# Moving the rotary query sums and the sample-query copies for head pairs 1 to 3 of the prompt attention phase from VectorE to GpSimd

A Trainium2 kernel in raw Bass, reviewed for correctness before it was run.

## The reference

~~~python
import math
import jax, jax.numpy as jnp
from jax import lax
import numpy as np
D_MODEL = 1024
BATCH = 1
SEQ = 1024
DEPTH = 2
DEC_BATCH = 8
DEC_SEQ = 1
PAST_LEN = 8192
PAGE_SIZE = 128
D_MIX = D_MODEL
S5_WIDTH = D_MIX // 4
S5_GROUP = 16
S5_GROUPS = S5_WIDTH // S5_GROUP
S5_STATE = 64
S5_DT_MIN = 1e-3
S5_DT_MAX = 1e-1
MLA_HEADS = 8
MLA_NOPE = 64
MLA_ROPE = 32
MLA_V = 64
MLA_WIDTH = MLA_HEADS * MLA_V
MLA_Q_LORA = D_MODEL // 4
MLA_KV_LORA = D_MODEL // 8
MLA_SCALE = (MLA_NOPE + MLA_ROPE) ** -0.5
ROPE_THETA = 10000.0
GLA_HEADS = 4
GLA_WIDTH = D_MIX - S5_WIDTH - MLA_WIDTH
GLA_DV = GLA_WIDTH // GLA_HEADS
GLA_DK = GLA_DV // 2
GLA_GATE_RANK = 16
GLA_GATE_NORM = 16.0
GLA_CHUNK = 64
D_FF = 11 * D_MODEL // 4
CONV_W = 3
QBLOCK = 128
RMS_EPS = 1e-6
NEG_INF = -1e30
IN_SPLITS = (S5_WIDTH, MLA_Q_LORA, MLA_KV_LORA, MLA_ROPE, GLA_HEADS * GLA_DK, GLA_HEADS * GLA_DK, GLA_WIDTH, GLA_GATE_RANK, GLA_WIDTH)
D_IN = sum(IN_SPLITS)
kernel_name = 'hymba_style_s5_mla_gla_convglu_step'
def _rmsnorm(x, g):
    x32 = x.astype(jnp.float32)
    y = x32 * lax.rsqrt(jnp.mean(x32 * x32, axis=-1, keepdims=True) + RMS_EPS)
    return (y * g.astype(jnp.float32)).astype(x.dtype)
def _rope(x, pos):
    half = MLA_ROPE // 2
    inv = ROPE_THETA ** (-jnp.arange(half, dtype=jnp.float32) / half)
    ang = pos.astype(jnp.float32)[:, None] * inv[None, :]
    cos = jnp.cos(ang)[None, :, None, :]
    sin = jnp.sin(ang)[None, :, None, :]
    x32 = x.astype(jnp.float32)
    x1, x2 = x32[..., :half], x32[..., half:]
    return jnp.concatenate([x1 * cos - x2 * sin, x1 * sin + x2 * cos], axis=-1).astype(x.dtype)
def _s5_combine(e1, e2):
    a1, b1 = e1
    a2, b2 = e2
    return a1 * a2, a2 * b1 + b2
def _s5_mixer(u, h0, a_re, a_im, log_dt, b_re, b_im, c_re, c_im, d, w_glu, b_glu):
    bsz, s = u.shape[:2]
    u32 = u.astype(jnp.float32).reshape(bsz, s, S5_GROUPS, S5_GROUP)
    lam = lax.complex(a_re.astype(jnp.float32), a_im.astype(jnp.float32))
    dt = jnp.exp(log_dt.astype(jnp.float32))[:, None]
    a_bar = jnp.exp(lam * dt)
    b_c = lax.complex(b_re.astype(jnp.float32), b_im.astype(jnp.float32))
    b_bar = ((a_bar - 1.0) / lam)[..., None] * b_c
    bu = jnp.einsum('bsgc,gpc->bsgp', u32.astype(jnp.complex64), b_bar)
    bu = bu.at[:, 0].add(a_bar[None] * h0)
    a_seq = jnp.broadcast_to(a_bar, bu.shape)
    _, h = lax.associative_scan(_s5_combine, (a_seq, bu), axis=1)
    c_c = lax.complex(c_re.astype(jnp.float32), c_im.astype(jnp.float32))
    y = jnp.real(jnp.einsum('bsgp,gcp->bsgc', h, c_c)) + d.astype(jnp.float32).reshape(S5_GROUPS, S5_GROUP) * u32
    y = jax.nn.gelu(y.reshape(bsz, s, S5_WIDTH))
    out = y * jax.nn.sigmoid(y @ w_glu.astype(jnp.float32) + b_glu.astype(jnp.float32))
    return out.astype(u.dtype), h[:, -1]
def _attn_block(q_lat, q_pe, q_pos, ckv, kpe, k_pos):
    s = (jnp.einsum('bqhl,bkl->bhqk', q_lat, ckv, preferred_element_type=jnp.float32)
         + jnp.einsum('bqhr,bkr->bhqk', q_pe, kpe, preferred_element_type=jnp.float32))
    mask = (k_pos[None, :] <= q_pos[:, None])[None, None]
    s = jnp.where(mask, s * MLA_SCALE, NEG_INF)
    p = jax.nn.softmax(s, axis=-1).astype(ckv.dtype)
    return jnp.einsum('bhqk,bkl->bqhl', p, ckv)
def _mla_attend(q_lat, q_pe, q_pos, ckv, kpe, k_pos):
    bsz, sq, h, l = q_lat.shape
    if sq > QBLOCK and sq % QBLOCK == 0:
        nb = sq // QBLOCK
        qb = q_lat.reshape(bsz, nb, QBLOCK, h, l).swapaxes(0, 1)
        pb = q_pe.reshape(bsz, nb, QBLOCK, h, MLA_ROPE).swapaxes(0, 1)
        posb = q_pos.reshape(nb, QBLOCK)
        out = lax.map(lambda a: _attn_block(a[0], a[1], a[2], ckv, kpe, k_pos), (qb, pb, posb))
        return out.swapaxes(0, 1).reshape(bsz, sq, h, l)
    return _attn_block(q_lat, q_pe, q_pos, ckv, kpe, k_pos)
def _mla_mixer(cq, ckv_raw, kpe_raw, pos, past, q_norm_g, w_qb, kv_norm_g, w_uk, w_uv):
    bsz, s = cq.shape[:2]
    q = (_rmsnorm(cq, q_norm_g) @ w_qb).reshape(bsz, s, MLA_HEADS, MLA_NOPE + MLA_ROPE)
    q_lat = jnp.einsum('bshn,lhn->bshl', q[..., :MLA_NOPE], w_uk)
    q_pe = _rope(q[..., MLA_NOPE:], pos)
    ckv = _rmsnorm(ckv_raw, kv_norm_g)
    kpe = _rope(kpe_raw[:, :, None, :], pos)[:, :, 0]
    if past is None:
        keys_ckv, keys_kpe, k_pos = ckv, kpe, pos
    else:
        past_ckv, past_kpe, past_pos = past
        keys_ckv = jnp.concatenate([past_ckv.astype(ckv.dtype), ckv], axis=1)
        keys_kpe = jnp.concatenate([past_kpe.astype(kpe.dtype), kpe], axis=1)
        k_pos = jnp.concatenate([past_pos, pos])
    o_lat = _mla_attend(q_lat, q_pe, pos, keys_ckv, keys_kpe, k_pos)
    o = jnp.einsum('bshl,lhv->bshv', o_lat, w_uv).reshape(bsz, s, MLA_WIDTH)
    return o, ckv, kpe
def _gla_chunked(q, k, v, logg, s0):
    bsz, s, h, dk = q.shape
    dv = v.shape[-1]
    c = math.gcd(s, GLA_CHUNK)
    n = s // c
    q = q.reshape(bsz, n, c, h, dk)
    k = k.reshape(bsz, n, c, h, dk)
    v = v.reshape(bsz, n, c, h, dv)
    b = jnp.cumsum(logg.reshape(bsz, n, c, h, dk), axis=2)
    b_last = b[:, :, -1:]
    qe = q * jnp.exp(b)
    ke = k * jnp.exp(-b)
    causal = jnp.tril(jnp.ones((c, c), dtype=bool))
    att = jnp.where(causal, jnp.einsum('bnihd,bnjhd->bnhij', qe, ke), 0.0)
    o_intra = jnp.einsum('bnhij,bnjhv->bnihv', att, v)
    u = jnp.einsum('bnjhd,bnjhv->bnhdv', k * jnp.exp(b_last - b), v)
    decay = jnp.exp(b_last[:, :, 0])
    def step(state, xs):
        dec, uc = xs
        return dec[..., None] * state + uc, state
    s_fin, s_prev = lax.scan(step, s0, (jnp.moveaxis(decay, 1, 0), jnp.moveaxis(u, 1, 0)))
    o_inter = jnp.einsum('bnihd,nbhdv->bnihv', qe, s_prev)
    return (o_intra + o_inter).reshape(bsz, s, h, dv), s_fin
def _gla_mixer(gq, gk, gv, glow, gr, s0, w_gate, b_gate, norm_g):
    bsz, s = gq.shape[:2]
    logg = jax.nn.log_sigmoid((glow @ w_gate + b_gate).astype(jnp.float32)) / GLA_GATE_NORM
    q = gq.astype(jnp.float32).reshape(bsz, s, GLA_HEADS, GLA_DK) * (GLA_DK ** -0.5)
    k = gk.astype(jnp.float32).reshape(bsz, s, GLA_HEADS, GLA_DK)
    v = gv.astype(jnp.float32).reshape(bsz, s, GLA_HEADS, GLA_DV)
    o, s_fin = _gla_chunked(q, k, v, logg.reshape(bsz, s, GLA_HEADS, GLA_DK), s0)
    o = _rmsnorm(o, norm_g.reshape(GLA_HEADS, GLA_DV)).reshape(bsz, s, GLA_WIDTH)
    out = o * jax.nn.silu(gr.astype(jnp.float32))
    return out.astype(gq.dtype), s_fin
def _conv_glu(x, buf, g, w_in, conv_w, conv_b, w_out):
    s = x.shape[1]
    hv = _rmsnorm(x, g) @ w_in
    val, gate = hv[..., :D_FF], hv[..., D_FF:]
    full = jnp.concatenate([buf.astype(gate.dtype), gate], axis=1)
    conv = conv_b + sum(conv_w[i] * full[:, i:i + s] for i in range(CONV_W))
    out = (jax.nn.gelu(conv) * val) @ w_out
    return out, full[:, -(CONV_W - 1):]
def _layer(x, pos, past, s5_h0, gla_s0, conv_buf, lw):
    h = _rmsnorm(x, lw['norm_mix_g'])
    p = h @ lw['w_in']
    cuts = np.cumsum(IN_SPLITS)[:-1].tolist()
    u_s5, cq, ckv_raw, kpe_raw, gq, gk, gv, glow, gr = jnp.split(p, cuts, axis=-1)
    o_s5, s5_h = _s5_mixer(u_s5, s5_h0, lw['s5_a_re'], lw['s5_a_im'], lw['s5_log_dt'], lw['s5_b_re'], lw['s5_b_im'],
                           lw['s5_c_re'], lw['s5_c_im'], lw['s5_d'], lw['s5_w_glu'], lw['s5_b_glu'])
    o_mla, ckv, kpe = _mla_mixer(cq, ckv_raw, kpe_raw, pos, past, lw['mla_q_norm_g'], lw['mla_w_qb'],
                                 lw['mla_kv_norm_g'], lw['mla_w_uk'], lw['mla_w_uv'])
    o_gla, gla_s = _gla_mixer(gq, gk, gv, glow, gr, gla_s0, lw['gla_w_gate'], lw['gla_b_gate'], lw['gla_norm_g'])
    mix = jnp.concatenate([o_s5, o_mla.astype(x.dtype), o_gla], axis=-1) @ lw['w_out']
    x = x + mix
    f, new_buf = _conv_glu(x, conv_buf, lw['norm_ffn_g'], lw['w_ffn_in'], lw['ffn_conv_w'], lw['ffn_conv_b'], lw['w_ffn_out'])
    x = x + f
    s5_out = jnp.stack([jnp.real(s5_h), jnp.imag(s5_h)], axis=-1)
    return x, ckv, kpe, s5_out, gla_s, new_buf
def setup_inputs(seed: int = 0) -> dict:
    key = jax.random.key(seed)
    ks = jax.random.split(key, 36)
    f32 = jnp.float32
    n_pages = PAST_LEN // PAGE_SIZE
    n_pool = (DEC_BATCH * n_pages * 5) // 4
    def nrm(i, shape, scale=1.0):
        return jax.random.normal(ks[i], shape, f32) * scale
    def gain(i, shape):
        return 1.0 + nrm(i, shape, 0.05)
    page_table = jax.random.permutation(ks[0], n_pool)[:DEC_BATCH * n_pages].reshape(DEC_BATCH, n_pages).astype(jnp.int32)
    return {
        'x_prompt': nrm(1, (BATCH, SEQ, D_MODEL)),
        'x_sample': nrm(2, (DEC_BATCH, DEC_SEQ, D_MODEL)),
        'cache_mla_ckv': nrm(3, (DEPTH, n_pool, PAGE_SIZE, MLA_KV_LORA)),
        'cache_mla_krope': nrm(4, (DEPTH, n_pool, PAGE_SIZE, MLA_ROPE)),
        'page_table': page_table,
        'state_s5': nrm(5, (DEPTH, DEC_BATCH, S5_GROUPS, S5_STATE, 2), 0.1),
        'state_gla': nrm(6, (DEPTH, DEC_BATCH, GLA_HEADS, GLA_DK, GLA_DV)),
        'state_ffn_conv': nrm(7, (DEPTH, DEC_BATCH, CONV_W - 1, D_FF)),
        'norm_mix_g': gain(8, (DEPTH, D_MODEL)),
        'w_in': nrm(9, (DEPTH, D_MODEL, D_IN), D_MODEL ** -0.5),
        's5_a_re': -0.5 + nrm(10, (DEPTH, S5_GROUPS, S5_STATE), 0.01),
        's5_a_im': math.pi * jnp.arange(S5_STATE, dtype=f32) + nrm(11, (DEPTH, S5_GROUPS, S5_STATE), 0.01),
        's5_log_dt': jax.random.uniform(ks[12], (DEPTH, S5_GROUPS), f32, math.log(S5_DT_MIN), math.log(S5_DT_MAX)),
        's5_b_re': nrm(13, (DEPTH, S5_GROUPS, S5_STATE, S5_GROUP), (2 * S5_GROUP) ** -0.5),
        's5_b_im': nrm(14, (DEPTH, S5_GROUPS, S5_STATE, S5_GROUP), (2 * S5_GROUP) ** -0.5),
        's5_c_re': nrm(15, (DEPTH, S5_GROUPS, S5_GROUP, S5_STATE), S5_STATE ** -0.5),
        's5_c_im': nrm(16, (DEPTH, S5_GROUPS, S5_GROUP, S5_STATE), S5_STATE ** -0.5),
        's5_d': nrm(17, (DEPTH, S5_WIDTH)),
        's5_w_glu': nrm(18, (DEPTH, S5_WIDTH, S5_WIDTH), S5_WIDTH ** -0.5),
        's5_b_glu': nrm(19, (DEPTH, S5_WIDTH), 0.01),
        'mla_q_norm_g': gain(20, (DEPTH, MLA_Q_LORA)),
        'mla_w_qb': nrm(21, (DEPTH, MLA_Q_LORA, MLA_HEADS * (MLA_NOPE + MLA_ROPE)), MLA_Q_LORA ** -0.5),
        'mla_kv_norm_g': gain(22, (DEPTH, MLA_KV_LORA)),
        'mla_w_uk': nrm(23, (DEPTH, MLA_KV_LORA, MLA_HEADS, MLA_NOPE), MLA_KV_LORA ** -0.5),
        'mla_w_uv': nrm(24, (DEPTH, MLA_KV_LORA, MLA_HEADS, MLA_V), MLA_KV_LORA ** -0.5),
        'gla_w_gate': nrm(25, (DEPTH, GLA_GATE_RANK, GLA_HEADS * GLA_DK), GLA_GATE_RANK ** -0.5),
        'gla_b_gate': nrm(26, (DEPTH, GLA_HEADS * GLA_DK), 0.01),
        'gla_norm_g': gain(27, (DEPTH, GLA_WIDTH)),
        'w_out': nrm(28, (DEPTH, D_MIX, D_MODEL), D_MIX ** -0.5),
        'norm_ffn_g': gain(29, (DEPTH, D_MODEL)),
        'w_ffn_in': nrm(30, (DEPTH, D_MODEL, 2 * D_FF), D_MODEL ** -0.5),
        'ffn_conv_w': nrm(31, (DEPTH, CONV_W, D_FF), CONV_W ** -0.5),
        'ffn_conv_b': nrm(32, (DEPTH, D_FF), 0.01),
        'w_ffn_out': nrm(33, (DEPTH, D_FF, D_MODEL), D_FF ** -0.5),
        'norm_final_g': gain(34, (D_MODEL,)),
    }
def reference(x_prompt, x_sample, cache_mla_ckv, cache_mla_krope, page_table, state_s5, state_gla, state_ffn_conv,
              norm_mix_g, w_in, s5_a_re, s5_a_im, s5_log_dt, s5_b_re, s5_b_im, s5_c_re, s5_c_im, s5_d, s5_w_glu, s5_b_glu,
              mla_q_norm_g, mla_w_qb, mla_kv_norm_g, mla_w_uk, mla_w_uv, gla_w_gate, gla_b_gate, gla_norm_g, w_out,
              norm_ffn_g, w_ffn_in, ffn_conv_w, ffn_conv_b, w_ffn_out, norm_final_g):
    bp, sp = x_prompt.shape[:2]
    bs, ss = x_sample.shape[:2]
    past_len = page_table.shape[1] * cache_mla_ckv.shape[2]
    pos_p = jnp.arange(sp)
    pos_s = past_len + jnp.arange(ss)
    past_pos = jnp.arange(past_len)
    xp, xd = x_prompt, x_sample
    ckv_p, kpe_p, s5_p, gla_p, conv_p = [], [], [], [], []
    ckv_s, kpe_s, s5_s, gla_s, conv_s = [], [], [], [], []
    for l in range(DEPTH):
        lw = dict(norm_mix_g=norm_mix_g[l], w_in=w_in[l], s5_a_re=s5_a_re[l], s5_a_im=s5_a_im[l], s5_log_dt=s5_log_dt[l],
                  s5_b_re=s5_b_re[l], s5_b_im=s5_b_im[l], s5_c_re=s5_c_re[l], s5_c_im=s5_c_im[l], s5_d=s5_d[l],
                  s5_w_glu=s5_w_glu[l], s5_b_glu=s5_b_glu[l], mla_q_norm_g=mla_q_norm_g[l], mla_w_qb=mla_w_qb[l],
                  mla_kv_norm_g=mla_kv_norm_g[l], mla_w_uk=mla_w_uk[l], mla_w_uv=mla_w_uv[l], gla_w_gate=gla_w_gate[l],
                  gla_b_gate=gla_b_gate[l], gla_norm_g=gla_norm_g[l], w_out=w_out[l], norm_ffn_g=norm_ffn_g[l],
                  w_ffn_in=w_ffn_in[l], ffn_conv_w=ffn_conv_w[l], ffn_conv_b=ffn_conv_b[l], w_ffn_out=w_ffn_out[l])
        xp, c1, k1, h1, g1, b1 = _layer(
            xp, pos_p, None,
            jnp.zeros((bp, S5_GROUPS, S5_STATE), jnp.complex64),
            jnp.zeros((bp, GLA_HEADS, GLA_DK, GLA_DV), jnp.float32),
            jnp.zeros((bp, CONV_W - 1, D_FF), xp.dtype), lw)
        ckv_p.append(c1.reshape(bp, sp // PAGE_SIZE, PAGE_SIZE, MLA_KV_LORA))
        kpe_p.append(k1.reshape(bp, sp // PAGE_SIZE, PAGE_SIZE, MLA_ROPE))
        s5_p.append(h1)
        gla_p.append(g1)
        conv_p.append(b1)
        past = (cache_mla_ckv[l][page_table].reshape(bs, past_len, MLA_KV_LORA),
                cache_mla_krope[l][page_table].reshape(bs, past_len, MLA_ROPE),
                past_pos)
        h0 = lax.complex(state_s5[l, ..., 0].astype(jnp.float32), state_s5[l, ..., 1].astype(jnp.float32))
        xd, c2, k2, h2, g2, b2 = _layer(xd, pos_s, past, h0, state_gla[l].astype(jnp.float32), state_ffn_conv[l], lw)
        ckv_s.append(c2)
        kpe_s.append(k2)
        s5_s.append(h2)
        gla_s.append(g2)
        conv_s.append(b2)
    y_prompt = _rmsnorm(xp, norm_final_g)
    y_sample = _rmsnorm(xd, norm_final_g)
    return (y_prompt, y_sample,
            jnp.stack(ckv_p), jnp.stack(kpe_p), jnp.stack(s5_p), jnp.stack(gla_p), jnp.stack(conv_p),
            jnp.stack(ckv_s), jnp.stack(kpe_s), jnp.stack(s5_s), jnp.stack(gla_s), jnp.stack(conv_s))
_drawn_inputs = setup_inputs
def setup_inputs(seed=0):
    import zlib
    import numpy as np
    out = dict(_drawn_inputs(seed))
    spreads = {}
    factors = {'cache_mla_ckv': 3.211,
     'cache_mla_krope': 5.81,
     's5_a_re': 15.954,
     's5_b_glu': 39.41,
     'mla_q_norm_g': 8.0,
     'gla_b_gate': 8.0,
     'ffn_conv_b': 7.254}
    for name, (base, spread) in spreads.items():
        noise = np.random.default_rng([zlib.crc32(name.encode()), seed]).standard_normal(out[name].shape)
        drawn = base * np.exp(spread * noise) if base else spread * noise
        out[name] = __import__('jax').numpy.asarray(drawn.astype(out[name].dtype))
    for name, factor in factors.items():
        out[name] = (out[name] * factor).astype(out[name].dtype)
    return out
~~~

## The kernel before

This version passed the check below.

Parts that the change does not touch are left out, as marked.

~~~python
import math
import concourse.bass as bass
from concourse import mybir
F32 = mybir.dt.float32
F32R = mybir.dt.float32r
I32 = mybir.dt.int32
U32 = mybir.dt.uint32
ALU = mybir.AluOpType
ACT = mybir.ActivationFunctionType
AX = mybir.AxisListType.X
P = 128
D_MODEL = 1024
SEQ = 1024
DEPTH = 2
SAMPLES = 8
PAST_LEN = 8192
PAGE = 128
TOKENS = SEQ + SAMPLES
NSPLIT = 3
NCOL = TOKENS // NSPLIT
KT = D_MODEL // P
S5_GROUPS, S5_CH, S5_STATE = 16, 16, 64
# ... lines 23 to 25 left out
HEADS, NOPE, ROPE, V_DIM, LATENT, Q_LORA = 8, 64, 32, 64, 128, 256
MLA_SCALE = (NOPE + ROPE) ** -0.5
GLA_HEADS, GLA_DK, GLA_DV, GLA_RANK, GLA_CHUNK = 4, 32, 64, 16, 64
GLA_NORM = 16.0
D_FF = 2816
FT = D_FF // P
EPS = 1e-6
NEG = -1e30
QT = SEQ // P
KEYS_ROW = 8
QW = P + SAMPLES
KEYS_GROUP = 4
GATHERS = PAST_LEN // (P * KEYS_ROW)
GROUPS = PAST_LEN // (P * KEYS_GROUP)
ROPE_ROW = 2 * KEYS_ROW
LAPS = GATHERS // 2
PAGES_GATHER = ROPE_ROW
ROWS_PAGE = PAGE // ROPE_ROW
C_U, C_CQ, C_CKV, C_KPE, C_GQ, C_GK, C_GV, C_GLOW, C_GR = 0, 256, 512, 640, 672, 800, 928, 1184, 1200
CONSTS = [("ident", P + 112), ("rope_swap", P), ("half_swap", P), ("causal", P), ("gla_mask", P),
# ... lines 46 to 51 left out
CONST_COLS = _n
# ... lines 53 to 59 left out
V_MIX, V_FFN, V_FIN, V_CW, V_CB, V_D, V_BGLU, V_QN, V_KVN, V_BG, V_GN = 0, 8, 16, 24, 90, 112, 114, 116, 118, 119, 120
def n3(t):
    return t.rearrange("p (n j) -> p n j", n=NSPLIT)
class Trunk:
    def __init__(self, nc, I, O, scratch):
# ... lines 65 to 101 left out
        self.ps = nc.alloc_psum_tensor("ps", [P, 8, 512], F32)
    def sb(self, name, shape, dt=F32):
        return self.nc.alloc_sbuf_tensor(name, shape, dt)
    def sem(self, name):
        s = self.nc.alloc_semaphore(name)
# ... lines 107 to 254 left out
    def project(self):
        nc, ps, xT, hc, rstd, wring, s5par = self.nc, self.ps, self.xT, self.hc, self.rstd, self.wring, self.s5par
        L, T, V, C = self.of_layer, self.T, self.V, self.C
# ... lines 258 to 308 left out
        Z, G = self.Z, self.G
        b256 = lambda a: a.unsqueeze(2).to_broadcast([P, S5_GROUPS, S5_CH])
        sg, nsg = C("sign"), C("nsign")
        with nc.Block() as block:
# ... lines 313 to 412 left out
            def _(dve):
                s = Steps(dve, a_dve)
                TT, TS, STT = dve.tensor_tensor, dve.tensor_scalar, dve.scalar_tensor_tensor
# ... lines 416 to 558 left out
    def s5_gla(self):
# ... lines 560 to 618 left out
        HW = SAMPLES + 1 + S5_CHUNKS
        YW = SAMPLES + S5_CHUNKS
        XW = YW + SAMPLES
        Z, G = self.Z, self.G
        X = big[:, R1 + 4112:R1 + 4112 + 16 * XW].rearrange("p (g k) -> p g k", g=16)
# ... lines 624 to 627 left out
        H = W(2048 + 16 * HW, 16 * HW).rearrange("p (g k) -> p g k", g=16)
# ... lines 629 to 634 left out
        Y = hc[:, 2:5, :].rearrange("p m n -> p (m n)")[:, 0:16 * YW].rearrange("p (g k) -> p g k", g=16)
# ... lines 636 to 649 left out
        RING = 6
# ... lines 651 to 655 left out
        S = [take(256) for _ in range(RING)]
# ... lines 657 to 663 left out
        SC = GLA_DK ** -0.5
        NB = QT
        GLU_BANK = (3, 0)
        V_BANKS = 6
        SWAP_V, SWAP_W = (6, 7, 6, 7), (2, 3, 4, 5)
        with nc.Block() as block:
            @block.sync
            def _(sp):
# ... lines 672 to 689 left out
                for m in range(2):
                    rows = sy[m * P:(m + 1) * P]
                    sp.dma_start(yT[:, m, 0:SEQ].rearrange("p (t k) -> p t k", t=S5_STEP), rows[:, :, SAMPLES:YW]).then_inc(b_yt, 16)
                    sp.dma_start(yT[:, m, SEQ:TOKENS], rows[:, 0, 0:SAMPLES]).then_inc(b_yt, 16)
                sp.dma_start(s0, L("state_gla").rearrange("b h d v -> (h d) b v")).then_inc(c_in, 16)
                sp.wait_ge(b_gte, 5)
# ... lines 696 to 719 left out
            def _(pe):
# ... lines 721 to 803 left out
                def first(n):
                    if n >= 1:
                        pe.wait_ge(c_attm, n)
                    for h in range(GLA_HEADS):
                        rows = slice(32 * h, 32 * h + 32)
                        pe.matmul(ps[:, 2 + h, 0:P], ke[rows, n * P:(n + 1) * P], qe[rows, n * P:(n + 1) * P],
                                  start=True, stop=True).then_inc(c_att, 1)
                    if n >= 1:
# ... lines 812 to 952 left out
            def _(dve):
                s = Steps(dve, b_dve)
                STT, TT = dve.scalar_tensor_tensor, dve.tensor_tensor
# ... lines 956 to 959 left out
                for j in range(S5_LEVELS):
                    n = 1 << j
                    low, high = [t[:, :, 0:n] for t in cs], [t[:, :, n:2 * n] for t in cs]
                    p1, p2 = (t[:, 0:16 * n].rearrange("p (g k) -> p g k", g=16) for t in (half1, half2))
                    re, im = (par(f"{part}{S5_LOG + j}").unsqueeze(2).to_broadcast([P, 16, n]) for part in "CS")
                    TT(p1, low[0], re, ALU.mult)
                    s.link(TT(p2, low[1], im, ALU.mult))
# ... lines 967 to 974 left out
                d3 = decay.rearrange("p (g k) -> p g k", g=16)
                s.link(dve.tensor_copy(d3, par("rho").unsqueeze(2).to_broadcast([P, 16, S5_CHUNKS])))
                s.link(dve.memset(d3[:, :, 0:1], 0.0))
                def forward(q):
# ... lines 979 to 999 left out
                back(3)
                b8 = lambda x: x.unsqueeze(2).to_broadcast([P, 16, SAMPLES])
                s.link(TT(gb(h0), gb(h0), b8(par("AR0")), ALU.mult))
                s.link(TT(gb(h0s), gb(h0s), b8(par("SA0")), ALU.mult))
# ... lines 1004 to 1022 left out
                TS = dve.tensor_scalar
                dve.sem_inc(c_st, 1)
                b64 = lambda t: t.unsqueeze(2).to_broadcast([P, 8, 64])
                def sample(part):
                    if part == 0:
# ... lines 1028 to 1047 left out
                def front(n):
                    dve.wait_ge(c_att, 4 * n + 4)
                    if n >= 2:
                        dve.wait_ge(c_o, n - 1)
                    TT(attm[n % 2], ps[:, 2:6, 0:P], gmask.unsqueeze(1).to_broadcast([P, 4, P]),
                       ALU.mult).then_inc(c_attm, 1)
                    dve.wait_ge(c_prod, n + 1)
# ... lines 1055 to 1068 left out
                def normalize(n):
# ... lines 1070 to 1073 left out
                    gs.link(dve.reciprocal(sn, sn))
                    TT(o4, o4, sn.unsqueeze(2).to_broadcast([w, 4, 64]), ALU.mult).then_inc(c_on, 1)
                def finish(n):
                    dve.wait_ge(c_ot, n + 1)
# ... lines 1078 to 1087 left out
                    if n >= 1:
                        finish(n - 1)
                    variance(n)
                    normalize(n)
                    if n in (1, 2):
                        residual(n - 1)
                    if 3 <= n <= 5:
                        sample(n - 3)
                finish(NB - 1)
                gated(0)
                variance(NB)
                normalize(NB)
                gated(1)
                finish(NB)
    def mla_prompt(self):
        nc, ps, hc, rstd, big = self.nc, self.ps, self.hc, self.rstd, self.big
        L, T, V, C, W = self.of_layer, self.T, self.V, self.C, self.W
        ident, ones, swap, causal = C("ident", P), C("ones"), C("rope_swap"), C("causal")
        d_tab = self.sem("d_tab")
        d_sq = self.sem("d_sq")
        d_ss = self.sem("d_ss")
        d_var = self.sem("d_var")
        d_rs = self.sem("d_rs")
        e_q = self.sem("e_q")
        d_sw = self.sem("d_sw")
        d_n = self.sem("d_n")
        d_tr = self.sem("d_tr")
        d_tre = self.sem("d_tre")
        d_kp = self.sem("d_kp")
        d_out = self.sem("d_out")
        e_w = [self.sem(f"e_w{i}") for i in range(2)]
        e_wv = self.sem("e_wv")
        e_ax = self.sem("e_ax")
        e_xa = self.sem("e_xa")
        e_xd = self.sem("e_xd")
        e_vm = self.sem("e_vm")
        e_va = self.sem("e_va")
        e_vd = self.sem("e_vd")
        e_s = self.sem("e_s")
        e_nb = self.sem("e_nb")
        e_p = self.sem("e_p")
        e_r = self.sem("e_r")
        e_t = self.sem("e_t")
        e_te = self.sem("e_te")
        e_ta = self.sem("e_ta")
        e_rt = self.sem("e_rt")
        e_o = self.sem("e_o")
        e_oe = self.sem("e_oe")
        e_dve = self.sem("e_dve")
        e_idx = self.sem("e_idx")
        self.first_k, self.first_r = nc.alloc_semaphore("first_k"), nc.alloc_semaphore("first_r")
        self.first_keys = [big[:, i * KEYS_ROW * LATENT:(i + 1) * KEYS_ROW * LATENT] for i in range(4)]
        self.first_rope = T(14, 2)[:, 0:4 * ROPE_ROW * ROPE].rearrange("p (b x) -> p b x", b=4)
        self.ckv_rows = self.I["cache_mla_ckv"].rearrange("l n (q s) c -> (l n q) (s c)", s=KEYS_ROW)
        self.rope_rows = self.I["cache_mla_krope"].rearrange("l n (q s) c -> (l n q) (s c)", s=ROPE_ROW)
# ... lines 1143 to 1148 left out
        wuv = take(HEADS * V_DIM)
        cosq, sinq = take(TOKENS)[0:64], take(TOKENS)[0:64]
        small_pT = [take(512) for _ in range(2)]
        rden = [take(2 * P) for _ in range(2)]
# ... lines 1153 to 1155 left out
        self.qs = qs = W(1024, 64).rearrange("p (b h) -> p b h", b=8)
        self.qr = qr = W(1088, 64).rearrange("p (b h) -> p b h", b=8)
        self.ckv_s, self.kpe_s, self.ct_s = W(1184, 8), self.wring[0:ROPE, 1192:1200], self.wring[0:8, 1200:1328]
        vt = big[:, 5 * TOKENS:5 * TOKENS + QT * 512].rearrange("p (t c) -> p t c", t=QT)
        ct = big[:, 16 * TOKENS:16 * TOKENS + 9 * P].rearrange("p (t c) -> p t c", t=9)
        kt = T(18)[:, 0:9 * ROPE].rearrange("p (t c) -> p t c", t=9)
        r2 = T(19)
        keys = [[T(0), T(1)], [T(12), T(13)]]
        query = [[T(14), T(15)], [T(20), T(21)]]
        prob, pT = [T(16), T(17)], [small_pT, [T(18), T(19)]]
        KQ = NOPE + ROPE
        PAIRS = HEADS // 2
        NV = 2 * QT
        order = [(z, q) for j in range(4) for z in range(2) for q in (QT - 1 - j, j)]
        units = [(p, z, q) for p in range(PAIRS) for z, q in order]
        NU = len(units)
        banks_of = [q // 4 + 1 for _, _, q in units]
        first_bank = [sum(banks_of[:i]) for i in range(NU + 1)]
        copied_by = ["DA"[g] if u % 2 == 0 else "A" for u in range(NU) for g in range(banks_of[u])]
        STEPS = "DAAADDDAAD"
        NS = len(STEPS)
        step_at = {v: j for j, v in enumerate((0, 1, 2, 4, 5, 6, 8, 9, 10, 12))}
        VALUES_BANK = 7
        kinds = STEPS
        step_of, values_of = {(0, j): j for j in range(NS)}, []
        for u in range(NU):
            p, v = u // NV, u % NV
            if v in step_at and p + 1 < PAIRS:
                step_of[p + 1, step_at[v]] = len(kinds)
                kinds += STEPS[step_at[v]]
            if v % 4 == 3:
                values_of.append(len(kinds))
                kinds += "V"
        def drained(eng, k):
            eng.wait_ge({"A": e_xa, "D": e_xd, "V": e_oe}[kinds[k]], kinds[:k + 1].count(kinds[k]))
        def copied(eng, at):
# ... lines 1192 to 1198 left out
        inverse = st[:, 12:16]
        chunk = lambda c: slice(c * NCOL, (c + 1) * NCOL)
        kchunk = lambda c: slice(c * 512, (c + 1) * 512)
        w_qb = L("mla_w_qb").rearrange("(k p) (h e) -> p k h e", p=P, h=HEADS)
        w_uk = L("mla_w_uk").rearrange("l h n -> l (h n)")
        W_LOADS = 16 * 9
        with nc.Block() as block:
            @block.sync
            def _(sp):
                for i in range(2):
                    sp.dma_start(T(2 + i), self.I["rope"][i]).then_inc(d_tab, 16)
                def weights(p):
# ... lines 1211 to 1213 left out
                    for k in range(2):
                        pair = w_qb[:, k, 2 * p:2 * p + 2, :]
                        heads = lambda t: t.rearrange("p (h e) -> p h e", h=2)
                        sp.dma_start(heads(wqn[w][:, k, :]), pair[:, :, 0:NOPE]).then_inc(e_w[w], 16)
                        sp.dma_start(heads(wqr[w][:, k, 0:64]), pair[:, :, NOPE:KQ]).then_inc(e_w[w], 16)
                        swapped = heads(wqr[w][:, k, 64:128])
                        sp.dma_start(swapped[:, :, 0:16], pair[:, :, NOPE + 16:KQ]).then_inc(e_w[w], 16)
                        sp.dma_start(swapped[:, :, 16:32], pair[:, :, NOPE:NOPE + 16]).then_inc(e_w[w], 16)
                    sp.dma_start(wuk[w], w_uk[:, p * P:(p + 1) * P]).then_inc(e_w[w], 16)
                weights(0)
                sp.dma_start(wuv, L("mla_w_uv").rearrange("l h n -> l (h n)")).then_inc(e_wv, 16)
                weights(1)
                sp.wait_ge(d_tre, 5)
                sp.dma_start(L("new_ckv_prompt").rearrange("b g p c -> p (b g) c"), ct[:, 0:QT, :]).then_inc(d_out, 16)
                sp.dma_start(L("new_ckv_sample").rearrange("b s c -> (b s) c"), ct[0:SAMPLES, QT, :]).then_inc(d_out, 16)
                sp.dma_start(L("new_krope_prompt").rearrange("b g p c -> p (b g) c"), kt[:, 0:QT, :]).then_inc(d_out, 16)
                sp.dma_start(L("new_krope_sample").rearrange("b s c -> (b s) c"), kt[0:SAMPLES, QT, :]).then_inc(d_out, 16)
                weights(2)
                weights(3)
                sp.wait_ge(d_out, 64)
            @block.gpsimd
            def _(pool):
                pool.wait_ge(d_n, 2)
                for pair in keys:
                    for k in pair:
                        pool.tensor_copy(k[NOPE:KQ, 0:SEQ], T(4)[NOPE:KQ, 0:SEQ]).then_inc(d_kp, 1)
                pool.wait_ge(d_kp, 4)
                pool.tensor_copy(self.idx_i[:, :, :], self.idx_f[:, :, :]).then_inc(e_idx, 1)
                pool.wait_ge(e_idx, 1)
                pool.wait_ge(e_s, (PAIRS - 1) * NV)
                for i in range(4):
                    at = bass.IndirectOffsetOnAxis(self.idx_i[:, 0, i:i + 1].bitcast(U32), 0)
                    pool.indirect_dma_start(self.first_rope[:, i, :], None, self.rope_rows, at).then_inc(self.first_r, 16)
                for i in range(4):
                    at = bass.IndirectOffsetOnAxis(self.idx_i[:, LAPS, i:i + 1].bitcast(U32), 0)
                    pool.indirect_dma_start(self.first_keys[i], None, self.ckv_rows, at).then_inc(self.first_k, 16)
            @block.tensor
            def _(pe):
                pe.wait_ge(d_sq, 1)
                self.product(pe, 3, [(ones, T(15))]).then_inc(d_ss, 1)
                pe.wait_ge(d_sq, 3)
                self.product(pe, 0, [(ones, T(13)), (ones, T(14))]).then_inc(d_ss, 1)
                pe.wait_ge(d_var, 2)
                self.product(pe, 0, [(swap, T(12))]).then_inc(d_sw, 1)
                pe.wait_ge(d_n, 1)
                for q in range(2):
                    for j in range(4):
                        t = 4 * q + j
                        last = pe.transpose(ps[:, 3 + q, j * P:(j + 1) * P], T(11)[:, t * P:(t + 1) * P], ident)
                    last.then_inc(d_tr, 1)
                pe.transpose(ps[0:8, 5, 0:P], T(11)[:, SEQ:TOKENS], ident).then_inc(d_tr, 1)
                pe.wait_ge(d_n, 2)
                for t in range(QT):
                    last = pe.transpose(ps[:, 6, t * ROPE:(t + 1) * ROPE], T(4)[0:ROPE, t * P:(t + 1) * P], ident[0:ROPE, 0:ROPE])
                last.then_inc(d_tr, 1)
                pe.transpose(ps[0:8, 7, 0:ROPE], T(4)[0:ROPE, SEQ:TOKENS], ident[0:ROPE, 0:ROPE]).then_inc(d_tr, 1)
                def step(p, j):
                    k, w = step_of[p, j], p % 2
                    if p == 0:
                        bank = 2 + k % 6
                        if k >= 6:
                            drained(pe, k - 6)
                    else:
                        bank = 7
                        drained(pe, k - 1)
                    if j == 0:
                        pe.wait_ge(e_w[w], W_LOADS * (p // 2 + 1))
                        last = pe.transpose(ps[:, bank, 0:P], wuk[w], ident)
                    elif j in (1, 2, 3):
                        for kk in range(2):
                            last = pe.matmul(ps[:, bank, 0:NCOL], wqn[w][:, kk, :], T(9 + kk)[:, chunk(j - 1)], start=(kk == 0), stop=(kk == 1))
                    elif j in (4, 5, 6):
                        for kk in range(2):
                            last = pe.matmul(ps[:, bank, 0:NCOL], wqr[w][:, kk, :], T(9 + kk)[:, chunk(j - 4)], start=(kk == 0), stop=(kk == 1))
                    elif j in (7, 8):
                        x = T(11)[:, kchunk(j - 7)]
                        last = pe.matmul(ps[:, bank, 0:x.shape[1]], wuk[w], x, start=True, stop=True)
                    else:
                        drained(pe, step_of[p, 0])
                        drained(pe, step_of[p, 3])
                        for z in range(2):
                            last = pe.matmul(ps[:, bank, z * SAMPLES:(z + 1) * SAMPLES], wukT[0:64, z, :], query[w][z][0:NOPE, SEQ:TOKENS],
                                             start=True, stop=True)
                    last.then_inc(e_ax, 1)
                def scores(u):
                    p, z, q = units[u]
                    if u % NV == 0:
                        pe.wait_ge(e_q, 2 * p + 2)
                        drained(pe, step_of[p, 8])
                        pe.wait_ge(d_kp, 4)
                    if u % 2 == 0 and u >= 4:
                        pe.wait_ge(e_p, u - 3)
                    if u % 2 == 1 and u >= 2:
                        pe.wait_ge(e_p, u - 1)
                    n = (q + 1) * P
                    for c in range(0, n, 512):
                        w = min(512, n - c)
                        last = pe.matmul(score_banks(u)[:, c:c + w], query[p % 2][z][0:KQ, q * P:(q + 1) * P],
                                         keys[p % 2][z][0:KQ, c:c + w], start=True, stop=True)
                    last.then_inc(e_s, 1)
                def transposes(u):
                    p, z, q = units[u]
                    pe.wait_ge(e_p, u + 1)
                    for g in range(banks_of[u]):
                        at = first_bank[u] + g
                        if at >= 2:
                            copied(pe, at - 2)
                        for kb in range(4 * g, min(4 * g + 4, q + 1)):
                            last = pe.transpose(ps[:, 5 + at % 2, (kb % 4) * P:(kb % 4 + 1) * P], prob[u % 2][:, kb * P:(kb + 1) * P], ident)
                        last.then_inc(e_t, 1)
                def values(i):
                    p, j = i // 4, i % 4
                    drained(pe, values_of[i] - 1)
                    pe.wait_ge(e_r, i + 1)
                    for w in range(2):
# ... lines 1329 to 1340 left out
                for j in range(NS):
                    step(0, j)
                drained(pe, 2)
                for u in range(3):
                    scores(u)
                drained(pe, 9)
                pe.wait_ge(e_wv, 16)
                for t in range(QT):
# ... lines 1349 to 1353 left out
                for u in range(NU):
                    p, v = u // NV, u % NV
                    transposes(u)
                    if u + 3 < NU:
                        scores(u + 3)
                    if v in step_at and p + 1 < PAIRS:
                        step(p + 1, step_at[v])
                    if v % 4 == 3:
                        values(u // 4)
            @block.scalar
            def _(act):
# ... lines 1365 to 1378 left out
                act.wait_ge(d_tr, 4)
                act.activation(kt[:, 0:QT, :].rearrange("p t c -> p (t c)"), ps[:, 6, 0:QT * ROPE], ACT.Copy).then_inc(d_tre, 1)
                act.wait_ge(d_tr, 5)
                act.activation(kt[0:8, QT, :], ps[0:8, 7, 0:ROPE], ACT.Copy).then_inc(d_tre, 1)
                act.activation(self.ckv_s, T(11)[:, SEQ:TOKENS], ACT.Copy)
                act.activation(self.kpe_s, T(4)[0:ROPE, SEQ:TOKENS], ACT.Copy)
                def drain(p, j):
                    k, w = step_of[p, j], p % 2
                    bank = 2 + k % 6 if p == 0 else VALUES_BANK
                    act.wait_ge(e_ax, NS * p + j + 1)
                    for z in range(2):
                        to = query[w][z][0:NOPE, chunk(j - 1)] if j < 4 else keys[w][z][0:NOPE, kchunk(j - 7)]
                        last = act.activation(to, ps[64 * z:64 * z + 64, bank, 0:to.shape[1]], ACT.Copy)
                    last.then_inc(e_xa, 1)
# ... lines 1393 to 1427 left out
                for u in range(NU):
                    p, v = u // NV, u % NV
                    if u and u % 4 == 0:
                        factors(u // 4 - 1)
                    copies(u)
                    if u + 2 < NU:
                        exponentials(u + 2)
                    if v in step_at and p + 1 < PAIRS and STEPS[step_at[v]] == "A":
                        drain(p + 1, step_at[v])
                factors(NU // 4 - 1)
            @block.vector
            def _(dve):
                TT, TS, STT = dve.tensor_tensor, dve.tensor_scalar, dve.scalar_tensor_tensor
                s = Steps(dve, e_dve)
                dve.wait_ge(d_tab, 32)
                s.link(TT(T(4), T(12), T(2), ALU.mult))
                dve.wait_ge(d_rs, 1)
                STT(T(11), T(11), V(V_KVN), r2, ALU.mult, ALU.mult).then_inc(d_n, 1)
                dve.wait_ge(d_sw, 1)
                s.link(TT(n3(T(12)), self.psn(0), n3(T(3)), ALU.mult))
                TT(T(4), T(4), T(12), ALU.add).then_inc(d_n, 1)
                dve.wait_ge(d_rs, 2)
                for m in range(2):
                    STT(T(9 + m), T(9 + m), V(V_QN + m), rstd[:, :], ALU.mult, ALU.mult).then_inc(d_n, 1)
                def drain(p, j):
                    k, w = step_of[p, j], p % 2
                    bank = 2 + k % 6 if p == 0 else VALUES_BANK
                    dve.wait_ge(e_ax, NS * p + j + 1)
                    if j == 0:
                        dve.tensor_copy(wukT[0:64, 0, :], ps[0:64, bank, 0:P])
                        dve.tensor_copy(wukT[0:64, 1, :], ps[64:128, bank, 0:P]).then_inc(e_xd, 1)
                    elif j < 7:
                        cols = chunk(j - 4)
                        TT(cosq[:, cols], ps[0:64, bank, 0:NCOL], T(2)[0:64, cols], ALU.mult)
                        last = s.link(TT(sinq[:, cols], ps[64:128, bank, 0:NCOL], T(3)[64:128, cols], ALU.mult))
                        dve.sem_inc(e_xd, 1)
                        if j == 6 and p == 0:
                            for z in range(2):
                                rotated(0, z)
                            rotated_samples(0)
                    else:
                        for z in range(2):
                            h = 2 * p + z
                            last = dve.tensor_copy(qs[:, :, h:h + 1], ps[:, bank, z * SAMPLES:(z + 1) * SAMPLES].unsqueeze(2))
                        last.then_inc(e_xd, 1)
                def rotated(p, z):
                    rows = slice(ROPE * z, ROPE * z + ROPE)
                    TT(query[p % 2][z][NOPE:KQ, :], cosq[rows], sinq[rows], ALU.add).then_inc(e_q, 1)
                def rotated_samples(p):
                    dve.wait_ge(e_q, 2 * p + 2)
                    for z in range(2):
                        h = 2 * p + z
                        for i in range(4):
                            dve.tensor_copy(qr[32 * i:32 * i + 32, :, h:h + 1], query[p % 2][z][NOPE:KQ, SEQ:TOKENS].unsqueeze(2))
                def maxima(u):
                    p, z, q = units[u]
                    n = (q + 1) * P
                    dve.wait_ge(e_s, u + 1)
                    two = score_banks(u)
                    s.link(TT(two[:, n - P:n], two[:, n - P:n], causal, ALU.add))
# ... lines 1488 to 1490 left out
                def reciprocals(i):
# ... lines 1492 to 1495 left out
                    for w in range(2):
                        last = dve.tensor_copy(rden[i % 2][:, w * P:(w + 1) * P].rearrange("p (z c) -> p z c", z=2),
                                               inverse[:, 1 - w:4 - w:2].unsqueeze(2).to_broadcast([P, 2, 64]))
                    last.then_inc(e_r, 1)
                def copies(u):
# ... lines 1501 to 1507 left out
                    dve.wait_ge(e_rt, i + 1)
                    blocks = hc[:, 2 + p, 0:SEQ].rearrange("p (a c) -> p a c", c=P)
                    TT(blocks[:, j:QT - j:QT - 1 - 2 * j, :], ps[:, VALUES_BANK, :].rearrange("p (w x c) -> p w x c", w=2, x=2)[:, :, 0, :],
                       rT.rearrange("p (w c) -> p w c", w=2), ALU.mult).then_inc(e_oe, 1)
                for j in (0, 4, 5, 6, 9):
                    drain(0, j)
                for u in range(3):
                    maxima(u)
                for t in range(1, QT, 2):
                    dve.wait_ge(e_vm, t + 1)
                    dve.tensor_copy(vt[:, t, :], ps[:, 6, :]).then_inc(e_vd, 1)
                dve.wait_ge(d_out, 64)
                for u in range(NU):
                    p, v = u // NV, u % NV
                    if u % 2 == 0:
                        copies(u)
                    if u and u % 4 == 0:
                        output(u // 4 - 1)
                    if u % 4 == 2:
                        reciprocals(u // 4)
                    if u + 3 < NU:
                        maxima(u + 3)
                    if v in step_at and p + 1 < PAIRS and STEPS[step_at[v]] == "D":
                        drain(p + 1, step_at[v])
                    if v in (9, 10) and p + 1 < PAIRS:
                        rotated(p + 1, v - 9)
                    if v == 11 and p + 1 < PAIRS:
                        rotated_samples(p + 1)
                output(NU // 4 - 1)
    def mla_sample(self):
        nc, ps, hc, big = self.nc, self.ps, self.hc, self.big
        L, T, V, C, W = self.of_layer, self.T, self.V, self.C, self.W
        ident = C("ident", P)
        f_zero = self.sem("f_zero")
        f_wuv = self.sem("f_wuv")
        f_self = self.sem("f_self")
        f_sd = self.sem("f_sd")
        f_k = [[self.first_k, self.sem("f_k0_1")], [self.sem(f"f_k1_{z}") for z in range(2)]]
        f_r = [self.first_r, self.sem("f_r1")]
        self.sems += [self.first_k, self.first_r]
        self.first_w = nc.alloc_semaphore("first_w")
        w_out = L("w_out").rearrange("(k p) n -> p k n", p=P)
        f_rl = self.sem("f_rl")
        f_t = self.sem("f_t")
        f_ea = self.sem("f_ea")
        f_ed = self.sem("f_ed")
        f_s = self.sem("f_s")
        f_mx = self.sem("f_mx")
        f_nb = self.sem("f_nb")
        f_p = self.sem("f_p")
        f_v = self.sem("f_v")
        f_oc = self.sem("f_oc")
# ... lines 1560 to 1567 left out
        KB = [self.first_keys + [None] * 4, [None] * SAMPLES]
# ... lines 1569 to 1574 left out
        KSETS = 2
        KT_ = [take(4 * 512, "big") for _ in range(KSETS)]
        RB = [self.first_rope, take(4 * ROPE_ROW * ROPE).rearrange("p (b x) -> p b x", b=4)]
# ... lines 1578 to 1598 left out
        GR = 2 * GATHERS
        S_BANK, V_BANK, RING = 3, (5, 6), ((0, 1), (2, 7))
# ... lines 1601 to 1626 left out
        with nc.Block() as block:
# ... lines 1628 to 1637 left out
            def _(pool):
                for n in range(GATHERS):
                    slot, lap = n % 2, n // 2
                    for z in range(2):
                        if n == 0 and z == 0:
                            continue
                        if n % 2 == 0:
# ... lines 1645 to 1657 left out
            def _(pe):
# ... lines 1659 to 1676 left out
                def rotated_scores(g):
# ... lines 1678 to 1681 left out
                    for c in range(2):
                        for i in range(4):
                            b, at = 4 * z + i, row_tile(c, i) * ROPE
                            pe.matmul(ps[32 * i:32 * i + 32, S_BANK + c, :], qr32[at:at + ROPE, 32 * b:32 * b + 32],
                                      rtb[at:at + ROPE, c * 512:(c + 1) * 512], start=True, stop=False)
                def scores(g, c):
                    z = g % 2
# ... lines 1689 to 1709 left out
                pe.matmul(x, W(1024, 64), self.ckv_s, start=True, stop=False)
                pe.matmul(x, W(1088, 64)[0:ROPE], self.kpe_s, start=False, stop=True).then_inc(f_self, 1)
                pe.wait_ge(f_sd, 1)
                pe.transpose(ps[0:8, 4, 0:64], px, ident[0:64, 0:64])
# ... lines 1714 to 1759 left out
            def _(act):
# ... lines 1761 to 1764 left out
                def reorder(g):
                    n, z = g // 2, g % 2
                    act.wait_ge(f_r[z], 64 * (n // 2) + 64)
                    if g >= 1:
                        act.wait_ge(f_t, order["rot", g - 1, 0] + 1)
                    keys = RB[z][:, :, (n % 2) * KEYS_ROW * ROPE:(n % 2 + 1) * KEYS_ROW * ROPE].rearrange("p b (t c) -> p t b c", c=ROPE)
                    turned = rord.rearrange("p (t b c) -> p t b c", b=4, c=ROPE)
                    act.activation(turned[:, 0:4], keys[:, 0:4], ACT.Copy)
                    act.activation(turned[:, 4:8, 0:2], keys[:, 4:8, 2:4], ACT.Copy)
# ... lines 1774 to 1801 left out
            def _(dve):
                TT, TS, STT = dve.tensor_tensor, dve.tensor_scalar, dve.scalar_tensor_tensor
# ... lines 1804 to 1810 left out
                dve.tensor_copy(q32.rearrange("p (b x) -> p b x", x=32)[:, :, 0:8], self.qs)
                dve.tensor_copy(qr32.rearrange("p (b x) -> p b x", x=32)[:, :, 0:8], self.qr)
                for z in range(2):
                    dve.tensor_copy(selT[:, z * P:(z + 1) * P].rearrange("p (i x) -> p i x", x=32)[:, :, 0:8],
# ... lines 1815 to 1874 left out
                for z in range(2):
                    rows = slice(64 * z, 64 * z + 64)
                    dve.tensor_copy(hc[rows, 2:6, SEQ:TOKENS], v[rows, :, z, :])
    def out_raw(self, m):
        at = (2, 3, 4, 5, 0, 1, 6, 7)[m] * D_MODEL
        return self.stream_raw[:, :, :].rearrange("p k n -> p (k n)")[:, at:at + D_MODEL]
    def out_and_ffn(self):
# ... lines 1882 to 1940 left out
        TT_BANKS = (FT + 3) // 4
        LINKS = 5
        PAIRS = FT // 2
        def last_pair(i):
            return isinstance(i, int) and i == PAIRS - 1
        def down_parts(i):
            if not last_pair(i):
                return [[x[:, :] for x in part] for part in (downH, downL)]
            return [[x[:, :, :].rearrange("p k c -> p (k c)") for x in part] for part in (upH, upL)]
        def pipeline(eng, up, down):
            up(0, 0)
            with eng.Fori(0, (PAIRS - 3) // 2) as j:
                for s in range(2):
                    up(2 * j + (s + 1), (s + 1) % 2)
                    down(2 * j + s, s)
            for i in range(PAIRS - 2, PAIRS):
                up(i, i % 2)
                down(i - 1, (i - 1) % 2)
            down(PAIRS - 1, (PAIRS - 1) % 2)
        with nc.Block() as block:
            @block.sync
            def _(sp):
# ... lines 1963 to 1975 left out
                def down_weights(f):
                    sp.wait_ge(g_ds, f + 1)
                    sp.dma_start(raw_down.unsqueeze(1), w_down[:, bass.ds(f, 1), :]).then_inc(g_wo, 16)
                for f in range(1, 3):
                    up_weights(f)
# ... lines 1981 to 1997 left out
            def _(pe):
                def mixed_ready(k):
                    pe.wait_ge(o_l, k + 1)
                def out(m):
# ... lines 2002 to 2009 left out
                    for k, (wh, wl, xh, xl) in enumerate(terms):
                        for i, (w, x) in enumerate(((wh, xh), (wl, xh), (wh, xl))):
                            for n in range(NSPLIT):
                                last = pe.matmul(ps[:, out_bank(m) + n, 0:NCOL], w, x[:, n * NCOL:(n + 1) * NCOL],
                                                 start=(k == 0 and i == 0), stop=(k == KT - 1 and i == 2))
                        last.then_inc(o_last, 1)
                for m in range(KT):
# ... lines 2017 to 2031 left out
                def up(i, parity):
                    for t in range(2):
                        f = 2 * i + t
                        for u, (bank, free) in enumerate(((3, g_gc), (0, g_vc))):
# ... lines 2036 to 2039 left out
                            self.split_product(pe, bank, [(upH[u][:, k, :], upL[u][:, k, :], sH[:, k, :], sL[:, k, :])
                                                          for k in range(KT)],
                                               stream_ready if isinstance(i, int) and f == 0 and u == 0 else None).then_inc(g_up[u], 1)
                def down(i, parity):
                    gone = 2 * i + 4 if not last_pair(i) else FT
# ... lines 2045 to 2149 left out
            def _(dve):
                TT, TS, STT = dve.tensor_tensor, dve.tensor_scalar, dve.scalar_tensor_tensor
# ... lines 2152 to 2240 left out
    def final(self):
        nc, ps, xT, hc, big, rstd = self.nc, self.ps, self.xT, self.hc, self.big, self.rstd
        C, V = self.C, self.V
# ... lines 2244 to 2248 left out
        HALF = D_MODEL // 2
# ... lines 2250 to 2253 left out
        RING = 3
# ... lines 2255 to 2327 left out
OUTPUTS = {
# ... lines 2329 to 2369 left out
def kernel(**inputs):
# ... lines 2371 to 2376 left out
    I = {n: nc.dram_tensor(f"in_{n}", a.shape, mybir.dt.from_np(a.dtype), kind="ExternalInput").ap() for n, a in arrays.items()}
    O = {n: nc.dram_tensor(f"out_{n}", s, F32, kind="ExternalOutput").ap() for n, s in OUTPUTS.items()}
    scratch = {"s5_u": nc.dram_tensor("scratch_u", (2 * P, TOKENS), F32, kind="Internal").ap(),
               "s5_y": nc.dram_tensor("scratch_y", (2 * P, S5_STEP, SAMPLES + S5_CHUNKS), F32, kind="Internal").ap(),
               "gla_v": nc.dram_tensor("scratch_v", (SAMPLES, GLA_HEADS * GLA_DV), F32, kind="Internal").ap()}
# ... lines 2382 to 2386 left out
~~~

## The change

In `mla_prompt`, VectorE drains projections, takes row maxima and also builds the rotary query rows of the next head pair. For pairs 1 to 3 the change gives GpSimd the `cosq + sinq` sums and the scatter of sample columns into `qr`, since GpSimd is otherwise idle there. Two semaphores, `e_qp` and `e_qs`, carry the new ordering to TensorE and VectorE and between GpSimd's own instructions. Pair 0 stays on VectorE.

~~~diff
--- before.py
+++ after.py
@@ -1108,8 +1108,10 @@
         d_ss = self.sem("d_ss")
         d_var = self.sem("d_var")
         d_rs = self.sem("d_rs")
         e_q = self.sem("e_q")
+        e_qp = self.sem("e_qp")
+        e_qs = self.sem("e_qs")
         d_sw = self.sem("d_sw")
         d_n = self.sem("d_n")
         d_tr = self.sem("d_tr")
         d_tre = self.sem("d_tre")
@@ -1239,8 +1241,23 @@
                         pool.tensor_copy(k[NOPE:KQ, 0:SEQ], T(4)[NOPE:KQ, 0:SEQ]).then_inc(d_kp, 1)
                 pool.wait_ge(d_kp, 4)
                 pool.tensor_copy(self.idx_i[:, :, :], self.idx_f[:, :, :]).then_inc(e_idx, 1)
                 pool.wait_ge(e_idx, 1)
+                for p in range(1, PAIRS):
+                    drained(pool, step_of[p, 6])
+                    if p == 2:
+                        pool.wait_ge(e_s, NV)
+                    if p == 3:
+                        pool.wait_ge(e_s, 2 * NV)
+                    for z in range(2):
+                        rows = slice(ROPE * z, ROPE * z + ROPE)
+                        pool.tensor_tensor(query[p % 2][z][NOPE:KQ, :], cosq[rows], sinq[rows], ALU.add).then_inc(e_qp, 1)
+                        pool.wait_ge(e_qp, 2 * p - 1 + z)
+                    for z in range(2):
+                        for i in range(4):
+                            pool.tensor_copy(qr[32 * i:32 * i + 32, :, 2 * p + z:2 * p + z + 1],
+                                             query[p % 2][z][NOPE:KQ, SEQ:TOKENS].unsqueeze(2)).then_inc(e_qs, 1)
+                            pool.wait_ge(e_qs, 8 * p - 7 + 4 * z + i)
                 pool.wait_ge(e_s, (PAIRS - 1) * NV)
                 for i in range(4):
                     at = bass.IndirectOffsetOnAxis(self.idx_i[:, 0, i:i + 1].bitcast(U32), 0)
                     pool.indirect_dma_start(self.first_rope[:, i, :], None, self.rope_rows, at).then_inc(self.first_r, 16)
@@ -1297,9 +1314,9 @@
                     last.then_inc(e_ax, 1)
                 def scores(u):
                     p, z, q = units[u]
                     if u % NV == 0:
-                        pe.wait_ge(e_q, 2 * p + 2)
+                        pe.wait_ge(e_q if p == 0 else e_qp, 2 * p if p else 2)
                         drained(pe, step_of[p, 8])
                         pe.wait_ge(d_kp, 4)
                     if u % 2 == 0 and u >= 4:
                         pe.wait_ge(e_p, u - 3)
@@ -1457,8 +1474,10 @@
                         dve.tensor_copy(wukT[0:64, 0, :], ps[0:64, bank, 0:P])
                         dve.tensor_copy(wukT[0:64, 1, :], ps[64:128, bank, 0:P]).then_inc(e_xd, 1)
                     elif j < 7:
                         cols = chunk(j - 4)
+                        if j == 4 and p >= 2:
+                            dve.wait_ge(e_qp, 2 * p - 2)
                         TT(cosq[:, cols], ps[0:64, bank, 0:NCOL], T(2)[0:64, cols], ALU.mult)
                         last = s.link(TT(sinq[:, cols], ps[64:128, bank, 0:NCOL], T(3)[64:128, cols], ALU.mult))
                         dve.sem_inc(e_xd, 1)
                         if j == 6 and p == 0:
@@ -1528,12 +1547,8 @@
                     if u + 3 < NU:
                         maxima(u + 3)
                     if v in step_at and p + 1 < PAIRS and STEPS[step_at[v]] == "D":
                         drain(p + 1, step_at[v])
-                    if v in (9, 10) and p + 1 < PAIRS:
-                        rotated(p + 1, v - 9)
-                    if v == 11 and p + 1 < PAIRS:
-                        rotated_samples(p + 1)
                 output(NU // 4 - 1)
     def mla_sample(self):
         nc, ps, hc, big = self.nc, self.ps, self.hc, self.big
         L, T, V, C, W = self.of_layer, self.T, self.V, self.C, self.W
~~~

## The check

The check is the build for the chip, then a run in the instruction-level simulator with its race detector on. The run must end, and the outputs must be finite and agree with the reference within bounds. The ways it can end:

A. it passes
B. a data race: two accesses to the same memory (SBUF, PSUM or DRAM) that nothing orders, a PSUM bank conflict among them
C. a semaphore race: a wait that different increments can meet, or an increment or clear that is not ordered with a wait and can change what the wait sees
D. deadlock or hang: instructions wait on each other for ever, whether the build finds the cycle, the simulator stops, or the run times out
E. NaN or inf turns up in an output or on the way
F. wrong values: finite, but they differ from the reference by more than the check allows
G. a read of memory that was never written or still holds another tile's data, or an access out of bounds
H. the build refuses the kernel: no space, an operand or instruction that the hardware rules do not allow, or a check of the builder such as low-precision accumulation
I. the chip stops the program with an error

## The review, before the run

**`cosq`/`sinq`, VectorE writes, GpSimd reads.** GpSimd waits with `drained(pool, step_of[p, 6])`. Step 6 is kind "D", so this is `e_xd`. Each pair has five D steps (0, 4, 5, 6, 9), so the waits are for 9, 14 and 19, which is exactly after `drain(p, 6)`. That increment is `dve.sem_inc(e_xd, 1)`, issued after `s.link` on the `sinq` product. The `cosq` product comes earlier on the same in-order engine. The earlier version already trusted such a chain: the first `wukT` copy has no increment, and TensorE reads it after the second copy's.

**`cosq`/`sinq`, overwritten by the next pair.** The guard is `if j == 4 and p >= 2: dve.wait_ge(e_qp, 2 * p - 2)`. It needs 2 for pair 2 and 4 for pair 3, which is both sums of the previous pair. Steps 5 and 6 follow in program order. Pair 1 overwrites what VectorE itself read for pair 0, as before.

**`query[p % 2]` rows 64 to 95, reused.** Pair 2 rewrites `query[0]` after `e_s >= NV`, so all 16 units of pair 0 have been scored. Pair 3 rewrites `query[1]` after `2 * NV`, covering units 16 to 31. VectorE's `rotated_samples(0)` read of `query[0]` precedes the `e_xd` count of 14 that GpSimd has already waited for. ScalarE's drains write only rows 0 to 63.

**`query`, read by `scores`.** TensorE waits `e_qp >= 2 * p` for p of 1 to 3, and `e_q >= 2` for pair 0. Each pair adds two increments on `e_qp`, on completion of the sums, so the counts 2, 4 and 6 match.

**GpSimd to itself.** The Trainium skill's "GPSIMD Engine Reference" says successive Pool instructions do not order its cores. Each sum is followed by a wait for `2 * p - 1 + z`, giving 1 to 6. Each copy is followed by `8 * p - 7 + 4 * z + i`, giving 1 to 24. Both sequences match the running totals, so the copies read finished sums.

**`qr`.** VectorE writes columns 0 and 1, GpSimd columns 2 to 7. VectorE's copies come before the `e_xd` increments GpSimd waits for, so even a coarse overlap test sees order. The later reader is in the next block.

**Early gathers.** `first_rope` covers T(14) and T(15), which are `query[0]`. The gather follows the last `e_qs` wait and `e_s >= 48`, so pair 2's scores and sample copies are finished. `first_keys` covers the rotary tables; `drain(3, 6)` has finished by GpSimd's own wait for 19.

**Deadlock.** TensorE asks for pair 1's sums in `scores(16)`, issued at u = 13. GpSimd needs VectorE's drain at u = 8, fed by TensorE's step at u = 8. The next demands are at u = 29 and 45, against drains at 24 and 40. The new VectorE waits at u = 21 and 37 need sums TensorE already needed at 13 and 29. GpSimd's `e_s` waits for 16 and 32 are long met by then.

**Semaphores.** Only GpSimd increments the new ones. They come from `self.sem`, like the others used across layers. Two more must fit; the total cannot be seen from the excerpt.

**Operands.** Both inputs of each sum start at partition 0 or 32, together, and the output starts at 64, all with 32 partitions. Everything is SBUF fp32, with no PSUM operand. The copies have matching shapes [32, 8, 1]. The arithmetic is the same fp32 add, so the values do not change.

**Least trust.** The GpSimd sum and copies whose output lies in another quadrant than the input. The visible GpSimd elementwise copies keep the same partitions. No page forbids the shift, and the skill's warning about reading another core's partitions implies such reads exist. A refusal by the builder is the main remaining risk.

Chances: A 0.87, B 0.04, C 0.01, D 0.02, E 0.01, F 0.01, G 0.01, H 0.03, I 0.00.

Forecast: A.

## The result

The version passed the check. It also gave the right result on a Trainium2 chip.

## An earlier try

An earlier version of this change failed with a data race:

~~~text
RaceCondition: Serialization hazard (Pool instruction with Q7 core 0 reading SBUF partitions 64-79 then Pool instruction with Q7 core 4 reading SBUF partitions 64-79): the earlier instruction is Pool instruction #73 and engine Pool is only synchronized with Pool instructions through #65 when the current instruction issues; two Q7 cores both reading, or both writing, the same 16 SBUF partitions at the same time can corrupt data and hang the Pool engine (seen on trn2 hardware). Make the Pool engine wait for the earlier instruction's completion before it issues the current one.
Earlier instruction:
I-3344 :  PL TensorCopy out=[dt.float32@wring_set+812103:[[8448, 32], [8, 8]]] in=[dt.float32@big_set+1475752:[[22704, 32], [1, 8]]]  update:S[e_qs]++1
Current instruction:
I-3348 :  PL DMACopy out=[dt.float32@big_set+14448:[[22704, 128], [1, 512]]] in=[dt.float32@in_cache_mla_krope_set:[[512, 10240], [1, 512]], dt.uint32@idx_i_set:[[96, 128], [1, 1]], R[Pool_last_index_3346]] queue=qPoolDynamic mode=Copy oob_is_err=True cce_op=AluOpType.bypass single_packet=False ant_dge_precooked=False  update:S[first_r]+=16
~~~

From that version to this one:

~~~diff
--- before.py
+++ after.py
@@ -1241,29 +1241,28 @@
                         pool.tensor_copy(k[NOPE:KQ, 0:SEQ], T(4)[NOPE:KQ, 0:SEQ]).then_inc(d_kp, 1)
                 pool.wait_ge(d_kp, 4)
                 pool.tensor_copy(self.idx_i[:, :, :], self.idx_f[:, :, :]).then_inc(e_idx, 1)
                 pool.wait_ge(e_idx, 1)
                 for p in range(1, PAIRS):
                     drained(pool, step_of[p, 6])
                     if p == 2:
                         pool.wait_ge(e_s, NV)
                     if p == 3:
-                        pool.wait_ge(e_qs, 1)
                         pool.wait_ge(e_s, 2 * NV)
                     for z in range(2):
                         rows = slice(ROPE * z, ROPE * z + ROPE)
                         pool.tensor_tensor(query[p % 2][z][NOPE:KQ, :], cosq[rows], sinq[rows], ALU.add).then_inc(e_qp, 1)
-                    pool.wait_ge(e_qp, 2 * p)
+                        pool.wait_ge(e_qp, 2 * p - 1 + z)
                     for z in range(2):
                         for i in range(4):
-                            last = pool.tensor_copy(qr[32 * i:32 * i + 32, :, 2 * p + z:2 * p + z + 1],
-                                                    query[p % 2][z][NOPE:KQ, SEQ:TOKENS].unsqueeze(2))
-                    last.then_inc(e_qs, 1)
+                            pool.tensor_copy(qr[32 * i:32 * i + 32, :, 2 * p + z:2 * p + z + 1],
+                                             query[p % 2][z][NOPE:KQ, SEQ:TOKENS].unsqueeze(2)).then_inc(e_qs, 1)
+                            pool.wait_ge(e_qs, 8 * p - 7 + 4 * z + i)
                 pool.wait_ge(e_s, (PAIRS - 1) * NV)
                 for i in range(4):
                     at = bass.IndirectOffsetOnAxis(self.idx_i[:, 0, i:i + 1].bitcast(U32), 0)
                     pool.indirect_dma_start(self.first_rope[:, i, :], None, self.rope_rows, at).then_inc(self.first_r, 16)
                 for i in range(4):
                     at = bass.IndirectOffsetOnAxis(self.idx_i[:, LAPS, i:i + 1].bitcast(U32), 0)
                     pool.indirect_dma_start(self.first_keys[i], None, self.ckv_rows, at).then_inc(self.first_k, 16)
             @block.tensor
             def _(pe):
~~~

## Which parts matter

Each of these was run through the same check:

- the change without its part at lines 1243 to 1243 (from `pool.wait_ge(e_s, (PAIRS - 1) * NV)`) of the kernel before: deadlocked ("DeadlockException: Deadlock detected! / simulate(): machine quiescent with 7 timeline(s) still parked — deadlock: /   core 0 I-3308: parked on SemWait { wait: SyncWait { sync_type: semaphore, id: 123, ant_name: Some("e_s"), wait_mode: sem_ge_imm, wait_value: Some(48), wait_reg: None }, receive_overhead_ns: 8 }")
- the change without its part at lines 1301 to 1301 (from `pe.wait_ge(e_q, 2 * p + 2)`) of the kernel before: deadlocked ("DeadlockException: Deadlock detected! / simulate(): machine quiescent with 7 timeline(s) still parked — deadlock: /   core 0 I-3328: parked on SemWait { wait: SyncWait { sync_type: semaphore, id: 119, ant_name: Some("e_xd"), wait_mode: sem_ge_imm, wait_value: Some(14), wait_reg: None }, receive_overhead_ns: 8 }")

## Why

**GpSimd against its own gathers.** This is the place an earlier try got wrong.

That try put one `e_qs` increment on the last copy of each pair. Its only wait on `e_qs` stood before pair 3's sums, so nothing waited for pair 3's copies before the first gather.

The message fits the code. The earlier instruction writes `wring_set+812103` with rows of 8448, which is partition 96, offset 1095. That is `qr` (offset 1088) at column 7, so p = 3, z = 1, i = 3. The later one writes `big_set+14448`, which is 14 × 1032, the start of `T(14)`, so it is the `first_rope` gather with i = 0.

Pool was synchronised through #65 and the copy is #73. Instructions #66 to #73 match the eight copies after the wait on pair 3's sums.

The two touch no common bytes in the reported reads: one reads `query`, the other `idx_i`. The conflict is between Q7 cores. The copy takes its input from partitions 64 to 95, and core 0 served partitions 64-79 there. The gather reads the index on all 128 partitions, with core 4 serving 64-79.

The new line `pool.wait_ge(e_qs, 8 * p - 7 + 4 * z + i)` reaches 24 after pair 3's last copy, and 24 copies have then incremented. Every GpSimd copy is complete before the gather issues.

**Sums to TensorE.** `pe.wait_ge(e_q if p == 0 else e_qp, 2 * p if p else 2)` asks for 2 on `e_q`, then 2, 4 and 6 on `e_qp`. Two sums per pair supply exactly that.

With the old wait put back, `scores(16)`, issued at u = 13, wants `e_q` at 4. Only `rotated(0, z)` still increments `e_q`, so it stops at 2. VectorE's drain of pair 2's step 6 comes at u = 24 and is never fed. GpSimd, which comes to pair 2 next, waits for `e_xd` at 14, the parked wait the tool prints.

With the GpSimd loop left out, nothing increments `e_qp`. TensorE stops at the same `scores(16)` and `e_s` stays at 16. GpSimd's wait for 48 is the one printed. Both runs show that producer and wait must move together.

**`cosq` and `sinq`.** GpSimd waits on `e_xd` for 9, 14 and 19, the count after each pair's step 6. A wait on step 5 would leave the last column chunk unordered (not run).

Reuse by the next pair is guarded by `dve.wait_ge(e_qp, 2 * p - 2)`. The code suggests this is already implied. Before `drain(2, 4)` at u = 21, VectorE runs `maxima(24)`, which waits for `e_s` at 25, and TensorE waited for `e_qp` at 2 before unit 16. The same chain holds for pair 3.

**`query` reuse.** GpSimd's waits on `e_s` for 16 and 32 cover the scores of the pair that last used the buffer. They too seem implied, since VectorE's drain of pair 2's step 6 comes after `maxima(27)` and that of pair 3's after `maxima(43)`.

**Not settled.** No run removes the VectorE guard, the two `e_s` waits, or the waits after all but the last copy. The earlier try had no wait between copies of a pair, and the report names only the gather. The body of `Steps.link` is left out. No timing is shown, so whether the move saves time is open.

## On a chip

The version gave the right result on a Trainium2 chip as well, so for this run little is left open. The tool message says that the kind of Q7 hazard it found in the earlier try can corrupt data and hang the Pool engine, as seen on trn2 hardware, and the Trainium skill's "GPSIMD Engine Reference" reports stale reads across cores. How often an unordered version would misbehave on a chip is not shown.

## The review in hindsight

The forecast was right. The deciding step was the count in "GpSimd to itself", with `e_qs` totals of 1 to 24, together with "The gather follows the last `e_qs` wait". That wait is what separates this version from the earlier try.

The reason given was narrower than the real one. The review used the waits only to show that "the copies read finished sums" and that `query[0]` was free when the gather overwrote it. It did not consider that two Q7 cores reading the same 16 partitions is itself a hazard, even when the tensors differ. The last copy reads `query[1]` and the gather reads `idx_i`, so a review by bytes would have passed the earlier try at this spot.

"Least trust" pointed at the copies whose output lies in another quadrant than the input, and one of those copies is in the earlier try's report. It feared a refusal by the builder, when the danger was that core 0 read partitions that core 4 reads in the gather. The message does not say that the shift caused this: by the usual split the input rows 64-79 belong to core 4 and the output rows 96-111 to core 6, neither to core 0.

## What to carry to other kernels

When work moves to GpSimd, list for each Pool instruction which core touches which partitions, inputs included. Do not take it for granted that core k handles partitions 16k to 16k+15: in the report core 0 read partitions 64-79 for a 32-partition copy whose input starts at partition 64. A later Pool instruction in which another core may read partitions that the copy reads, or write partitions that it writes, such as a gather reading its index, then needs a wait that covers that copy's completion, or an explicit drain, even if no bytes are shared. When a producer changes engine, change its semaphore and every wait on it together: each half alone deadlocked here.
